# A change to a kernel

A Trainium2 kernel in raw Bass. Each change is traced through the code before it is run; then its result is given, and at the end why.

## The inputs

From the reference program:

~~~python
D_MODEL = 1024
BATCH = 1
SEQ = 256
DEPTH = 2
DEC_BATCH = 8
DEC_SEQ = 4
PAST_LEN = 2048
PAGE_SIZE = 128
N_META = 16
CONV_WIDTH = 31
D_CONV = D_MODEL
N_HEADS = D_MODEL // 64
QK_NOPE = 64
QK_ROPE = 32
V_HEAD = 64
KV_LORA = 4 * QK_NOPE
Q_LORA = D_MODEL // 2
ROPE_BASE = 10000.0
Q_BLOCK = 128
D_FF = 2816
N_EXPERTS = 8
TOP_K = 2
D_EXPERT = 7 * D_MODEL // 2
N_CONV_LAYERS = (DEPTH + 1) // 2
N_ATTN_LAYERS = DEPTH // 2
N_DENSE_LAYERS = (DEPTH + 1) // 2
N_MOE_LAYERS = DEPTH // 2
ALPHA = (2.0 * DEPTH) ** 0.25
BETA = (8.0 * DEPTH) ** -0.25
SM_SCALE = (QK_NOPE + QK_ROPE) ** -0.5
LN_EPS = 1e-5
RMS_EPS = 1e-6
kernel_name = 'conformer_mla_hybrid_decode_step'
~~~

The reference program's inputs, by name, type and shape:

~~~text
x_prompt: float32 [1, 256, 1024]
x_sample: float32 [8, 4, 1024]
state_conv: float32 [1, 8, 30, 1024]
cache_ckv: float32 [1, 160, 128, 256]
cache_krope: float32 [1, 160, 128, 32]
page_table: int32 [8, 16]
meta_tokens: float32 [16, 1024]
conv_w_in: float32 [1, 1024, 2048]
conv_b_in: float32 [1, 2048]
conv_w_dw: float32 [1, 31, 1024]
conv_b_dw: float32 [1, 1024]
conv_ln_g: float32 [1, 1024]
conv_ln_b: float32 [1, 1024]
conv_w_out: float32 [1, 1024, 1024]
mla_w_in: float32 [1, 1024, 800]
mla_g_q: float32 [1, 512]
mla_g_kv: float32 [1, 256]
mla_w_uq: float32 [1, 512, 16, 96]
mla_w_uk: float32 [1, 256, 16, 64]
mla_w_uv: float32 [1, 256, 16, 64]
mla_w_out: float32 [1, 16, 64, 1024]
ffn_w_gu: float32 [1, 1024, 5632]
ffn_w_down: float32 [1, 2816, 1024]
moe_w_router: float32 [1, 1024, 8]
moe_w_gu: float32 [1, 8, 1024, 7168]
moe_w_down: float32 [1, 8, 3584, 1024]
ln_g: float32 [2, 2, 1024]
ln_b: float32 [2, 2, 1024]
~~~

## The kernel

This version passes the check below. Parts that the changes do not touch are left out, as marked.

~~~python
from contextlib import ExitStack
import numpy as np
import concourse.bass as bass
from concourse import mybir
F32 = mybir.dt.float32
F32R = mybir.dt.float32r
I32 = mybir.dt.int32
ALU = mybir.AluOpType
ACT = mybir.ActivationFunctionType
AX = mybir.AxisListType.X
P = 128
D = 1024
DC = D // P
SEQ, N_META, DEC_B, DEC_T = 256, 16, 8, 4
T_P = SEQ + N_META
T_S = DEC_B * DEC_T
T = T_P + T_S
PAST, PAGE = 2048, 128
PAGES = PAST // PAGE
TAPS = 31
HIST = TAPS - 1
HEADS, NOPE, ROPE, VH = 16, 64, 32, 64
LORA, QLORA = 256, 512
RC = LORA // P
# ... lines 25 to 28 left out
ALPHA = (2.0 * DEPTH) ** 0.25
SM_SCALE = (NOPE + ROPE) ** -0.5
LN_EPS, RMS_EPS = 1e-5, 1e-6
NEG = -1e30
TB = [(0, P), (P, P), (2 * P, T - 2 * P)]
TAIL0 = 2 * P
TAIL = T - TAIL0
QT = T_P - TAIL0
PE_TAPS = 15
DIAGS = 28
# ... lines 39 to 63 left out
        order.extend((kind, s, part) for part in range(2 * HALVES[s]))
# ... lines 65 to 100 left out
        before = phases[n - 1] if n else None
# ... lines 102 to 149 left out
def rope_tables():
    half = ROPE // 2
# ... lines 152 to 157 left out
def build(nc, x_prompt, x_sample, state_conv, cache_ckv, cache_krope, page_table, meta_tokens,
# ... lines 159 to 166 left out
    def place(name, off, shape, dt=F32):
        size = int(np.prod(shape[1:])) * 4
        assert base + off + size <= limit, (name, off, size)
        return nc.alloc_sbuf_tensor_at(name, shape, dt, offset=base + off)
    def sem(name):
        return ctx.enter_context(nc.semaphore(name))
    class Region:
        def __init__(self, start, end):
            self.at, self.end = start, end
        def __call__(self, name, shape, dt=F32):
            t = place(name, self.at, shape, dt)
            self.at += int(np.prod(shape[1:])) * 4
            self.at = -(-self.at // 32) * 32
            assert self.at <= self.end, (name, self.at, self.end)
            return t
    KB = 1024
    ACTV = T * DC * 4
# ... lines 184 to 187 left out
    A0 = 96 * KB
# ... lines 189 to 196 left out
    ident = cst("ident", [P, P])
    ones = cst("ones", [P, P])
    before = cst("before", [P, P])
    rstd = cst("rstd", [P, T])
# ... lines 201 to 223 left out
    diag = cv("diag", [P, DIAGS, P])
# ... lines 225 to 236 left out
    causal_s = at_("causal_s", [P, HEADS, DEC_T])
# ... lines 238 to 248 left out
    qlt = at_("qlt", [P, RC, HEADS, TAIL])
    qrt = at_("qrt", [P, HEADS, TAIL])
    kt = at_("kt", [P, 2, 4, LORA])
    key_f = at_("key_f", [P, QT])
    row_f = at_("row_f", [P, 1])
    tailq = [kt[:, 1, 2 * i:2 * i + 2].rearrange("p a (b n) -> p (a b) n", b=2)[:, 0:RC + 1] for i in range(2)]
    cq = Region(cq_at, LIM)
# ... lines 256 to 258 left out
    rms_kv = place("rms_kv", A0 + 3 * ACTV + 8 * KB, [P, T])[:]
    wuk = kt[:].rearrange("p a b r -> p (a b r)").rearrange("p (c n) -> p c n", c=RC)
    pa = Region(A0 + 3 * ACTV, Z0)
# ... lines 262 to 265 left out
    sc = place("sc", 48 * KB + third, [P, 2, 2, 3 * P])
    pT = place("pT", 72 * KB + third, [P, 2, 2, 3 * P])
    kvn = [place("kvn0", A0 + ACTV, [P, PAGES, LORA]), place("kvn1", A0 + 3 * ACTV, [P, PAGES, LORA])]
    krn = [place("krn0", A0 + ACTV + PAGES * LORA * 4, [P, PAGES, ROPE]),
           place("krn1", A0 + 3 * ACTV + PAGES * LORA * 4, [P, PAGES, ROPE])]
    NQ = HEADS * DEC_T
# ... lines 272 to 293 stand in the diff
    w_rt = mo("w_rt", [P, DC, NEXP])
    lt8 = mo("lt8", [P, NEXP, NEXP])
    cmp_ = mo("cmp_", [P, MAX_JOBS, NEXP])
    cmp2 = mo("cmp2", [P, NEXP, NEXP])
    place_ab = mo("place_ab", [P, 2, 3, NEXP])
    gt8 = mo("gt8", [P, 3, NEXP, NEXP])
# ... lines 300 to 358 left out
    ps = ctx.enter_context(nc.psum_tensor("ps", [P, 8, 512], F32))
# ... lines 360 to 402 left out
    attc = sem("attc")
# ... lines 404 to 419 left out
    mla_pe = sem("mla_pe")
    mla_dve = sem("mla_dve")
    mla_act = sem("mla_act")
    p_k, p_kc, p_vr, p_vrc, p_ql, p_qc, p_sc, p_sm, p_ex, p_nm, p_tr, p_pt, p_pv, p_v, p_vc = [
        sem("pa_" + n) for n in ("keys", "keys_copied", "value_rows", "value_rows_copied", "qlat", "qcopied", "scores", "max", "exp",
# ... lines 425 to 433 stand in the diff
    rt_act = sem("rt_act")
    rt_const = sem("rt_const")
    table_ready = sem("table_ready")
    m_g, m_gh, m_gl, m_sg, m_h, m_hT, m_hTc, m_hTl, m_yc = [
        sem("mo_" + n) for n in ("rows_turned", "g_hi", "g_lo", "silu", "h", "h_t", "hT_hi", "hT_lo", "y_copied")]
    f_gt, f_gh, f_gl, f_sm, f_sp, f_hm, f_hp, f_t, f_th, f_tl, f_ts, f_fl = [
# ... lines 440 to 513 left out
    def split_copies(u, out, src):
# ... lines 515 to 519 left out
        if U_UQ <= u < U_MOUT:
# ... lines 521 to 523 left out
            for c in range(4):
                res.append((o[:, c, 0:256].rearrange("p (h d) -> p h d", h=4), s[:, c, :, 0:NOPE]))
                res.append((o[:, c, 256:384].rearrange("p (h d) -> p h d", h=4), s[:, c, :, NOPE:NOPE + ROPE]))
                sw = o[:, c, 384:512].rearrange("p (h b d) -> p h b d", h=4, b=2)
# ... lines 528 to 539 left out
    def tail_values(to, i):
        a, q = divmod(i, 2)
        rows = slice(VH * a, VH * a + VH)
        return to[rows, q:DC:2, TAIL0:T], ps[rows, q + 4 * a, 0:4 * TAIL].rearrange("p (i t) -> p i t", t=TAIL)
    def score_banks(j):
        return 2 + 2 * (j % 2)
    def turned(s):
# ... lines 547 to 552 stand in the diff
        return max([q for q in range(k) if raw_place(q) == raw_place(k)], default=None)
    def first_raw(k):
        i = raw_place(k)
        return raw[:, i] if i < RAW else raw_more[i - RAW][:]
    def first_ready(k):
# ... lines 558 to 576 left out
        return bass.AP(tensor=a.tensor, offset=a.offset, ap=[a.ap[0], [HIST + DEC_T, DEC_B], [1, DEC_T], [1, TAPS]])
# ... lines 578 to 583 left out
    def _(sp):
# ... lines 585 to 594 left out
        half = HIST * 4
        for b in range(2):
            sp.dma_start(hist[0:half, b], state_conv[0, 4 * b:4 * b + 4].rearrange("s t d -> (s t) d")).then_inc(hist_ld, 16)
# ... lines 598 to 612 left out
        def fetch(numbers, b):
            for p, pg in enumerate(numbers):
                sp.dma_start(kvn[b][:, p, :], cache_ckv[0, bass.ds(pg, 1)].rearrange("a k r -> k (a r)")
                             ).then_inc(kv_ready[b][p // 4], 16)
# ... lines 617 to 629 left out
        with sp.Fori(1, DEC_B // 2) as it:
            for b in range(2):
                numbers = page_numbers(it * 2 + b)
                sp.wait_ge(s_pv, it * 2 + (b - 1))
# ... lines 634 to 654 left out
        for k, (kind, x, s, part) in enumerate(FIRST_UNITS):
# ... lines 656 to 770 left out
    def _(act):
        own = [0]
        def chain(ins):
            own[0] += 1
            ins.then_inc(act_own, 1)
            act.wait_ge(act_own, own[0])
# ... lines 777 to 787 left out
        def split(u, it=None, late=False):
# ... lines 789 to 823 left out
        for m in range(8):
# ... lines 825 to 828 left out
            nc.scalar.activation(gate[:, m % 2], ps[:, group_bank(G_CIN + m) + 1, 0:T], ACT.Sigmoid,
                                 bias=b_in[:, DC + m:DC + m + 1]).then_inc(gate_ready, 1)
# ... lines 831 to 837 left out
        def root(n):
            squares(n, (DC - 2, DC - 1))
            act.wait_ge(ln_ready, ln_base(n + 1))
            nc.scalar.activation(rstd[:], rstd[:], ACT.Sqrt, bias=eps[:, 0:1]).then_inc(ln_std, 1)
        def layer_norm(n, out, func, g, b):
            root(n)
            for c in range(DC):
                act.wait_ge(ln_scaled, DC * n + c + 1)
                nc.scalar.activation(out[:, c], work[:, c], func, scale=g(c), bias=b(c))
                nc.scalar.activation(x_hi[:, c], work[:, c], func, scale=g(c), bias=b(c)).then_inc(ln_hi, 1)
# ... lines 848 to 850 left out
        for i in range(4):
            split(U_COUT + i + AHEAD)
            if i == 1:
                act.wait_ge(edge_copied, 1)
                act.dma_start(new_conv_p[0, 0], edge[HALF:HALF + HIST, 0]).then_inc(edge_out, 16)
                for s_ in range(DEC_B):
                    act.dma_start(new_conv_s[0, s_, HIST - DEC_T:HIST], edge[DEC_T * s_:DEC_T * s_ + DEC_T, 1]).then_inc(edge_out, 16)
        squares(1, range(DC - 2))
        layer_norm(1, xres, ACT.Identity, lambda c: lng[:, 0, c:c + 1], lambda c: lnb[:, 0, c:c + 1])
        def gate_silu(r, it=0):
# ... lines 861 to 887 left out
        nc.scalar.activation(rstd[:], ps[:, 6, 0:T], ACT.Sqrt, scale=1.0 / QLORA, bias=eps[:, 1:2]).then_inc(rms_rt, 1)
        act.wait_ge(group_free, G_MIN + 3)
        nc.scalar.activation(sq[:, 4:6], ckvT[:], ACT.Square).then_inc(mla_act, 1)
        for c in range(4):
            act.wait_ge(mla_dve, c + 1)
            nc.scalar.activation(cq_hi[:, c], cq_f[:, c], ACT.Copy, scale=g_q[:, c:c + 1])
            nc.scalar.activation(cq_f[:, c], cq_f[:, c], ACT.Copy, scale=g_q[:, c:c + 1]).then_inc(cq_hi_done, 1)
        act.wait_ge(mla_pe, 2)
        nc.scalar.activation(rms_kv, ps[:, 7, 0:T], ACT.Sqrt, scale=1.0 / LORA, bias=eps[:, 1:2]).then_inc(rms_rt, 1)
# ... lines 897 to 911 left out
        act.dma_start(new_ckv_p[0, 0, TAIL0:T_P], ckvN[0:QT, 2]).then_inc(stores, 16)
        act.dma_start(new_kr_p[0, 0, TAIL0:T_P], krN[0:QT, 2]).then_inc(stores, 16)
        act.dma_start(new_ckv_s[0].rearrange("b t r -> (b t) r"), ckvN[QT:TAIL, 2]).then_inc(stores, 16)
        act.dma_start(new_kr_s[0].rearrange("b t r -> (b t) r"), krN[QT:TAIL, 2]).then_inc(stores, 16)
        for i in range(1, 4):
            split(U_UQ + i + AHEAD)
        def soft(j):
# ... lines 919 to 922 left out
            for a in range(2):
                for o, c0, c1 in ((0, 0, P), (1, P, 3 * P)) if j < PAIRS else ((0, 0, T_P),):
                    last = nc.scalar.activation(sc[:, b, a, c0:c1], ps[:, score_banks(j) + a, c0:c1], ACT.Exp, scale=SM_SCALE,
                                                bias=pst[:, b, 1, a, o:o + 1], accum_out=pst[:, b, 2, a, o:o + 1])
            last.then_inc(p_ex, 1)
        def pt_copy(j):
# ... lines 929 to 931 left out
            nc.scalar.activation(pT[:, j % 2], ps[:, 0:2, 0:3 * P], ACT.Copy).then_inc(p_pt, 1)
        act.wait_ge(mla_pe, 4)
        for q, bank in enumerate(WUK_BANKS):
            last = nc.scalar.activation(wukT[:, 2 * q:2 * q + 2], ps[:, bank, :].rearrange("p (j r) -> p j r", j=2), ACT.Copy)
        last.then_inc(mla_act, 1)
        for q, bank in enumerate(K_BANKS):
            act.wait_ge(p_k, q + 1)
            nc.scalar.activation(kn_[:, 2 * q:2 * q + 2].rearrange("p a n -> p (a n)"), ps[:, bank, :], ACT.Copy).then_inc(p_kc, 1)
        for n in range(2):
            act.wait_ge(p_ql, n + 1)
            for a in range(2):
                last = nc.scalar.activation(qlt[:, :, 8 * n + a:8 * n + 8:2, :], ps[:, 2 + 2 * n + a, 0:8 * TAIL].rearrange(
                    "p (c h t) -> p c h t", c=RC, h=4), ACT.Copy)
            last.then_inc(p_qc, 1)
        for j in range(PAIRS + 3):
            if j <= PAIRS:
                soft(j)
            if j == 0:
                for q, bank in enumerate(K_BANKS):
                    act.wait_ge(p_vr, q + 1)
# ... lines 952 to 991 stand in the diff
            nc.scalar.activation(x_hi[:, 2 * q:2 * q + 2, 0:TAIL0], qnT[:, 2 * q:2 * q + 2, 0:TAIL0], ACT.Copy).then_inc(ln_hi, 1)
        act.wait_ge(p_v, 1)
        for i in range(4):
            at, of = tail_values(x_hi, i)
            nc.scalar.activation(at, of, ACT.Copy).then_inc(ln_hi, 1)
# ... lines 997 to 1000 left out
        for c in range(DC):
            act.wait_ge(ln_scaled, DC * 3 + c + 1)
            nc.scalar.activation(xres[:, c], work[:, c], ACT.Identity, scale=lng[:, 2, c:c + 1], bias=lnb[:, 2, c:c + 1]
                                 ).then_inc(ln_hi, 1)
        act.wait_ge(stores, 9 * 16)
        for i in range(6):
# ... lines 1007 to 1010 left out
            nc.scalar.activation(xt[0:n, b, 512 * hf:512 * hf + 512], ps[0:n, ROW_BANKS[i], :], ACT.Copy).then_inc(rt_act, 1)
        act.wait_ge(rt_dve, 1)
        nc.scalar.activation(tk[:, 3], tk[:, 2], ACT.Exp).then_inc(rt_act, 1)
        def y_out(j):
            act.wait_ge(unit_used, j * JOB_UNITS + (FIRST_JOBS * JOB_UNITS + U_MOE))
            act.wait_ge(y_st, j * 16 + ZERO_STORES * 16)
            nc.scalar.activation(y_row[:], ps[:, 4:6, :].rearrange("p b n -> p (b n)"), ACT.Copy).then_inc(m_yc, 1)
            act.wait_ge(m_yc, j + 1)
            act.dma_start(rows_out[bass.ds(j * SLOTS + PLACES, SLOTS)], y_row[:]).then_inc(y_st, 16)
        def rows_upper(n, bank):
            act.wait_ge(m_g, n)
            nc.scalar.activation(g_hi[:], ps[:, bank:bank + 2, :].rearrange("p b (c s) -> p (b c) s", s=SLOTS), ACT.Copy).then_inc(m_gh, 1)
        def split_moe(k, j):
# ... lines 1024 to 1026 left out
            nc.scalar.activation(w_hi[:, u % SPLIT], raw[:, u % RAW], ACT.Copy).then_inc(hi_done, 1)
        def split_first(k):
# ... lines 1029 to 1031 left out
            nc.scalar.activation(w_hi[:, n % F_SPLIT], first_raw(k), ACT.Copy).then_inc(hi_done, 1)
        def gathered_upper(c):
# ... lines 1034 to 1036 left out
            nc.scalar.activation(g_s[:, :, c], of[:, 0:FIRST_JOBS * HALF].rearrange("p (x n) -> p x n", x=FIRST_JOBS), ACT.Copy).then_inc(f_gh, 1)
# ... lines 1038 to 1043 left out
        for k in range(len(FIRST_UNITS) + 1):
# ... lines 1045 to 1063 left out
            if e in LAST_DOWNS:
# ... lines 1065 to 1069 left out
                nc.scalar.activation(y_s[x], ps[:, 6 if x == "H" else 7, :], ACT.Copy).then_inc(f_fl, 1)
# ... lines 1071 to 1075 left out
            if e in TURNS and e != ROWS_AFTER:
                x, s = TURNS[e]
                act.wait_ge(f_t, len([q for q in TURNS if q <= e]))
                if x == "H":
                    nc.scalar.activation(hT_hi[:, 0:4], ps[:, 2, :].rearrange("p (c s) -> p c s", s=SLOTS), ACT.Copy)
                    nc.scalar.activation(hT_x[:], ps[:, 3, 0:256].rearrange("p (c s) -> p c s", s=SLOTS), ACT.Copy).then_inc(f_th, 1)
# ... lines 1082 to 1084 left out
        def job(j, last=False):
            for k in range(JOB_UNITS):
# ... lines 1087 to 1097 left out
                if k - 1 in TURN_AFTER:
# ... lines 1099 to 1101 left out
                    nc.scalar.activation(hT_hi[:, to], of, ACT.Copy).then_inc(m_hTc, 1)
                if k - 1 == NEXT_AFTER and not last:
                    rows_upper(j + 2, 6)
                if k - 1 == NEXT_AFTER and last:
                    act.wait_ge(last_pe, 1)
                    nc.scalar.activation(comb[:], ps[:, 6, 0:3 * P], ACT.Copy).then_inc(last_act, 1)
        with act.Fori(0, last_job) as j:
            job(j)
        act.dma_start(gbc[:], ln_g[1, 1:2].broadcast_to([P, D])).then_inc(fin_ld, 16)
# ... lines 1111 to 1126 left out
    def _(v):
        V = nc.vector
        n_own = [0]
        def mark(ins):
            n_own[0] += 1
            ins.then_inc(dve, 1)
        def settle():
            v.wait_ge(dve, n_own[0])
        def chain(ins):
            mark(ins)
            settle()
        def split(u, it=None, late=False):
# ... lines 1139 to 1278 left out
        def ffn_h(r, it=0):
# ... lines 1280 to 1291 left out
            V.tensor_tensor(ls, htmp[:, r % 2], hs.bitcast(F32), ALU.subtract).then_inc(h_split, 1)
# ... lines 1293 to 1315 left out
        for c in range(4):
            V.tensor_tensor(cq_f[:, c], cq_f[:, c], rstd[:], ALU.mult).then_inc(mla_dve, 1)
        for c in range(4):
            v.wait_ge(cq_hi_done, c + 1)
            V.tensor_tensor(cq_lo[:, c], cq_f[:, c], cq_hi[:, c].bitcast(F32), ALU.subtract).then_inc(cq_lo_done, 1)
# ... lines 1321 to 1332 left out
        V.tensor_tensor(ckvT[:], ckvT[:], rms_kv.unsqueeze(1).broadcast_to([P, RC, T]), ALU.mult).then_inc(mla_dve, 1)
# ... lines 1334 to 1343 left out
        v.wait_ge(attc, 7)
# ... lines 1345 to 1347 left out
        def maxima_of(j):
# ... lines 1349 to 1361 left out
            V.tensor_scalar(neg, top, -SM_SCALE, None, ALU.mult).then_inc(p_sm, 1)
        def norm(j):
# ... lines 1364 to 1366 left out
            if j < PAIRS:
# ... lines 1368 to 1370 left out
                V.tensor_tensor(blocks, blocks, inv.unsqueeze(3).broadcast_to([P, 2, 3, P]), ALU.mult).then_inc(p_nm, 1)
            else:
                chain(V.reciprocal(inv[:, :, 0], total[:, :, 0]))
                row = sc[:, b, :, 0:T_P]
                V.tensor_tensor(row, row, inv[:, :, 0:1].broadcast_to([P, 2, T_P]), ALU.mult).then_inc(p_nm, 1)
# ... lines 1376 to 1378 left out
        def tail_queries():
            v.wait_ge(p_qc, 2)
            v.wait_ge(qrt_ld, 16 * 16)
            for i in range(2):
                for c in range(RC):
                    V.tensor_copy(tailq[i][:, c].rearrange("p (h q) -> p h q", h=8), qlt[:, c, 8 * i:8 * i + 8, 0:QT])
                V.tensor_copy(tailq[i][:, RC].rearrange("p (h q) -> p h q", h=8), qrt[:, 8 * i:8 * i + 8, 0:QT]).then_inc(tail_ready, 1)
# ... lines 1386 to 1395 left out
        for j in range(PAIRS - 2, PAIRS):
            v_copy(j)
        v.wait_ge(p_pv, PAIRS + 1)
        for i in range(2):
            last = V.tensor_copy(qlt[:, :, 8 * i:8 * i + 8, 0:QT], ps[:, 6 + i, 0:RC * P].rearrange("p (c h q) -> p c h q", c=RC, h=8))
# ... lines 1401 to 1415 stand in the diff
                V.tensor_scalar(kn[b][:, c], ckvT[:, c, bass.ds(s * DEC_T + T_P, DEC_T)], 1.0, None, ALU.mult)
            V.tensor_scalar(kn[b][:, RC], krT[:, bass.ds(s * DEC_T + T_P, DEC_T)], 1.0, None, ALU.mult)
            for p in range(4):
# ... lines 1419 to 1513 stand in the diff
            at, of = tail_values(x_lo, i)
            V.tensor_tensor(at, of, tail_values(x_hi, i)[0].bitcast(F32), ALU.subtract).then_inc(x_split, 1)
        split(U_MOUT + 1, late=True)
        for i in range(4):
            split(U_MOUT + i + AHEAD)
# ... lines 1519 to 1522 left out
        def acc_start(b):
            n = TB[b][1]
            ins = V.tensor_scalar(acc[0:n, b], xt[0:n, b], ALPHA, None, ALU.mult)
            if b == 2:
                ins.then_inc(rt_dve, 1)
        def rows_lower_part(b):
            n = TB[b][1]
            v.wait_ge(rt_act, 2 * b + 2)
            V.tensor_tensor(xt_lo[0:n, b], xt[0:n, b], xt_hi[0:n, b].bitcast(F32), ALU.subtract).then_inc(rows_lo, 1)
# ... lines 1532 to 1554 left out
        V.tensor_tensor(tk[:, 2], tk[:, 1], tk[:, 0], ALU.subtract).then_inc(rt_dve, 1)
# ... lines 1556 to 1560 left out
        chain(V.scalar_tensor_tensor(out=key, in0=counts, scalar=float(NEXP), in1=eidx[:], op0=ALU.mult, op1=ALU.subtract))
# ... lines 1562 to 1569 left out
        mark(V.scalar_tensor_tensor(out=over, in0=sign, scalar=-float(HALF), in1=counts, op0=ALU.mult, op1=ALU.add))
# ... lines 1571 to 1573 left out
        mark(V.scalar_tensor_tensor(out=first_row, in0=rank_e, scalar=-float(NEXP - len(SMALL)), in1=light, op0=ALU.add, op1=ALU.mult))
        chain(V.tensor_scalar(limit_, sign, float(HALF), float(SLOTS), ALU.mult, ALU.add))
        mark(V.scalar_tensor_tensor(out=jobs[:], in0=over, scalar=float(SLOTS), in1=more, op0=ALU.is_gt, op1=ALU.add))
        mark(V.scalar_tensor_tensor(out=first_row, in0=heavy, scalar=float(len(SMALL)), in1=first_row, op0=ALU.mult, op1=ALU.add))
        chain(V.scalar_tensor_tensor(out=key, in0=plain, scalar=float(4 * T), in1=limit_, op0=ALU.mult, op1=ALU.add))
# ... lines 1579 to 1586 left out
        chain(V.scalar_tensor_tensor(out=first_row, in0=first_row, scalar=float(HALF), in1=dyn, op0=ALU.mult, op1=ALU.add))
# ... lines 1588 to 1623 left out
        def split_moe(k, j):
            u = U_MOE + k
            v.wait_ge(hi_done, j * JOB_UNITS + (SPLIT_FIRST + u + 1))
            V.tensor_tensor(w_lo[:, u % SPLIT], raw[:, u % RAW], w_hi[:, u % SPLIT].bitcast(F32), ALU.subtract).then_inc(lo_done, 1)
        def split_first(k):
            n = SPLIT_NO[k]
            v.wait_ge(hi_done, U_MOE + n + 1)
            V.tensor_tensor(w_lo[:, n % F_SPLIT], first_raw(k), w_hi[:, n % F_SPLIT].bitcast(F32), ALU.subtract).then_inc(lo_done, 1)
# ... lines 1632 to 1688 left out
        def job(j, last=False):
# ... lines 1690 to 1749 left out
    def _(pe):
# ... lines 1751 to 1754 left out
        def linear(u, g, nk, layout, xh, xl, it=None, first=True, last=True, free=True, chunks=None, arrive=False):
            off = 0 if it is None else it * 6
# ... lines 1757 to 1773 left out
        X = (lambda k: x_hi[:, k], lambda k: x_lo[:, k])
# ... lines 1775 to 1795 left out
        def idle(n, bank):
            for _ in range(n):
                nc.tensor.matmul(ps[:, bank, :], idle_w[:], idle_w[:].unsqueeze(1).broadcast_to([P, 4, P]), start=True, stop=True,
                                 skip_group_check=True)
# ... lines 1800 to 1808 left out
        def taps(m):
# ... lines 1810 to 1814 left out
            for t in range(PE_TAPS):
# ... lines 1816 to 1818 left out
                nc.tensor.matmul(ps[:, 6 + m % 2, 0:T_P], d, u_p[:, m, t:t + T_P], start=t == 0, stop=t == PE_TAPS - 1,
                                 skip_group_check=True).then_inc(diag_used, 1)
# ... lines 1821 to 1872 left out
        for c in range(DC):
            cs = slice(P * (c % 4), P * (c % 4) + P)
            nc.tensor.matmul(ps[HALF:HALF + HIST, 6 + c // 4, cs], u_p[:, c, T_P:T_P + HIST], ident[:], start=True, stop=True,
                             skip_group_check=True)
# ... lines 1877 to 1966 left out
        def scores(j):
# ... lines 1968 to 2003 left out
        def pv(j):
# ... lines 2005 to 2016 left out
        def tail_pv():
            pe.wait_ge(p_pt, PAIRS + 1)
            pe.wait_ge(p_vc, PAIRS)
            for i in range(2):
                for c in range(RC):
                    for t, nk in enumerate((P, P, QT)):
                        m = nc.tensor.matmul(ps[:, 6 + i, P * c:P * c + P], ckvN[0:nk, t, P * c:P * c + P],
                                             pT[0:nk, PAIRS % 2, i, P * t:P * t + P], start=t == 0, stop=t == 2, skip_group_check=True)
# ... lines 2025 to 2027 left out
        for j in range(PAIRS + 4):
            if j < PAIRS:
                scores(j)
# ... lines 2031 to 2034 left out
            if 2 <= j < PAIRS + 3:
                turn(j - 2)
            if j >= 3:
                if j - 3 < PAIRS:
                    pv(j - 3)
# ... lines 2040 to 2133 stand in the diff
        for h in range(HEADS):
            r0 = VH * (h % 2)
            bank, c0 = (h % 4) // 2 + 4 * (h % 2), TAIL * (h // 4)
            for c in range(RC):
                m = nc.tensor.matmul(ps[r0:r0 + VH, bank, c0:c0 + TAIL], wuv[:, c, VH * h:VH * h + VH], qlt[:, c, h],
                                     start=c == 0, stop=c == RC - 1, skip_group_check=True)
        m.then_inc(p_v, 1)
        idle(5, 3)
# ... lines 2142 to 2265 left out
        for kind, x, s, part in FIRST_SEQ:
# ... lines 2267 to 2294 left out
        def job(j, last=False):
# ... lines 2296 to 2379 left out
~~~

## The check

Each version is built for the chip and then run in the instruction-level simulator with its race detector on. The run must end, and the outputs must be finite and agree with the reference within bounds. A version can fail by a data race, a semaphore race, a deadlock, NaN or inf, wrong values, a read of memory that it has not written, or a refusal by the build. The simulator fills memory that was never written with NaN and refuses most reads of bytes that still belong to an earlier tile. The race detector takes semaphore waits and drains, with what follows from them, as order. Queue order serves between TensorE's matmuls and transposes, except in the row-tile case below; on another engine it does not order a compute instruction's write after an earlier compute instruction's read, whatever the distance. It also counts as data races, when nothing orders them, two engines on one PSUM bank and 32-partition quadrant, reads included; two matmuls from different row tiles of one tiling mode into one bank and quadrant; and two Pool instructions in which different Q7 cores both read or both write the same 16 partitions, the cores being counted from each operand's start partition. A wait on an engine's compute instruction covers its earlier compute instructions. Most reads of SBUF or PSUM bytes last written under another tensor's name are refused, padding included.

## Change 1, to the kernel above

~~~diff
--- before.py
+++ after.py
@@ -272,22 +272,28 @@
     sa = Region(wukT_at, cq_at)
     sb_ = Region(qrT_at, wukT_at)
     sc_ = Region(Z, causal_t_at)
-    ss = [sa("ss0", [P, PAGES, NQ]), sb_("ss1", [P, PAGES, NQ])]
-    kr4 = sa("kr4", [P, 2, P])
     qs = [sa("qs0", [P, RC, NQ]), sc_("qs1", [P, RC, NQ])]
     qsr = [sa("qsr0", [P, 4, NQ]), sc_("qsr1", [P, 4, NQ])]
     kn = [sa("kn0", [P, RC + 1, DEC_T]), sc_("kn1", [P, RC + 1, DEC_T])]
-    knN = [rstd[:, 0:LORA + 2], sc_("knN1", [P, LORA + 2])]
-    sn = [sa("sn0", [P, NQ]), sc_("sn1", [P, NQ])]
-    mx = [sa("mx0", [P, 2 * NQ]), sc_("mx1", [P, 2 * NQ])]
+    knN = [rstd[:, 0:LORA], sc_("knN1", [P, LORA])]
     dg = [sa("dg0", [P, NQ]), sc_("dg1", [P, NQ])]
-    m1 = [sa("m10", [P, 1]), sc_("m11", [P, 1])]
-    sw = Region(48 * KB, 96 * KB)
-    v_hi = [sw("v_hi0", [P, PAGES, LORA + 2], F32R), sw("v_hi1", [P, PAGES, LORA + 2], F32R)]
-    v_lo = [place("v_lo0", A0 + ACTV, [P, PAGES, LORA], F32R), place("v_lo1", A0 + 3 * ACTV, [P, PAGES, LORA], F32R)]
-    pp = sw("pp", [P, PAGES, 2 * NQ], F32R)
-    o_sb = sw("o_sb", [P, LORA + 2])
-    fold = sw("fold", [P, NQ])
+    kT = place("kT", 48 * KB, [P, 4, RC, 4 * P])
+    sp_ = Region(64 * KB, 72 * KB)
+    p_s = sp_("p_s", [P, 2, 4 * P])
+    p_t = sp_("p_t", [P, 2 * 4, P])
+    sm = Region(88 * KB, 96 * KB)
+    krT4 = sm("krT4", [P, 4, P])
+    o_sb = sm("o_sb", [P, LORA + 1])
+    fold = sm("fold", [P, NQ])
+    swap_ = sm("swap_", [P, P])
+    mask_q = sm("mask_q", [P, DEC_T])
+    pn_s = sm("pn_s", [P, DEC_T])
+    pn_t = sm("pn_t", [P, NQ])
+    sn = [sm(f"sn{b}", [P, DEC_T]) for b in range(2)]
+    mx3 = [sm(f"mx3_{b}", [P, 3]) for b in range(2)]
+    mx = [sm(f"mx{b}", [P, 1]) for b in range(2)]
+    minus_mx = [sm(f"minus_mx{b}", [P, 1]) for b in range(2)]
+    p_sums = [sm(f"p_sums{b}", [P, 2]) for b in range(2)]
     mo = Region(Z, LIM)
     xt = mo("xt", [P, 3, D])
     acc = mo("acc", [P, 3, D])
@@ -425,9 +431,10 @@
                                  "normed", "transposed", "ptcopied", "pv", "v", "vcopied")]
     kv_ready = [[sem(f"kv_ready{b}_{g}") for g in range(4)] for b in range(2)]
     kr_ready = [[sem(f"kr_ready{b}_{g}") for g in range(4)] for b in range(2)]
-    s_q, s_t, s_kt, s_sc, s_mt, s_dg, s_mb, s_sh, s_ex, s_vh, s_vl, s_pl, s_oc, s_fin, s_st, s_pv, s_free, s_kn = [
-        sem("sa_" + n) for n in ("q_copied", "k_transposed", "kt_copied", "scores", "max_t", "diag", "max_bc",
-                                 "shifted", "exp", "v_hi", "v_lo", "p_lo", "o_copied", "o_turned", "settled", "pv", "seq_done", "kr_copied")]
+    s_q, s_t, s_ka, s_kd, s_kn, s_nw, s_sc, s_mx, s_sw, s_nb, s_ex, s_pt, s_pn, s_pa, s_pd, s_pv, s_oc, s_fin, s_free = [
+        sem("sa_" + n) for n in ("queries", "keys_turned", "keys_copied_act", "keys_copied_dve", "bank_2_copied", "new_turned", "scores", "max",
+                                 "max_swapped", "max_of_both", "exp", "p_turned", "new_p_turned", "p_copied_act", "p_copied_dve", "pv", "o_copied",
+                                 "o_turned", "seq_done")]
     rt_pe = sem("rt_pe")
     rt_dve = sem("rt_dve")
     rt_logits = sem("rt_logits")
@@ -547,6 +554,15 @@
         if s < STEPS - 1:
             return slice(0, 8), ps[:, 6:8, :].rearrange("p b (c s) -> p (b c) s", s=SLOTS)
         return slice(8, 12), ps[:, 0, :].rearrange("p (c s) -> p c s", s=SLOTS)
+    def pages_at(s, i):
+        return (3, 6)[s % 2] + i
+    O_BANK, SWAP_AT, NEW_AT, MASK_AT = 5, 384, 256, 264
+    def new_copied(s):
+        return 4 * s if s else 1
+    def kr_copied(s, i):
+        return new_copied(s) + 1 + i * (2 if s else 1)
+    def pn_copied(s):
+        return new_copied(s + 1) + 2
     def raw_place(k):
         return k % F_RAW if k < SWITCH else (U_MOE + k) % RAW
     def last_in_place(k):
@@ -952,40 +968,38 @@
                     nc.scalar.activation(vn[:, q // 2, 512 * (q % 2):512 * (q % 2) + 512], ps[:, bank, :], ACT.Copy).then_inc(p_vrc, 1)
             if j >= 2:
                 pt_copy(j - 2)
-        def k_copy(s, b, g):
-            act.wait_ge(s_t, s * 4 + (g + 1))
-            if not isinstance(s, int) or s * 4 + g >= 2:
-                act.wait_ge(s_sc, s * 4 + (g - 1))
-            for c in range(2):
-                last = nc.scalar.activation(kt[:, g % 2, 2 * c:2 * c + 2], ps[:, c, 0:512].rearrange(
-                    "p (a r) -> p a r", a=2), ACT.Copy)
-            last.then_inc(s_kt, 1)
-        def v_upper(b, g):
-            nc.scalar.activation(v_hi[b][:, 4 * g:4 * g + 4, 0:LORA], kvn[b][:, 4 * g:4 * g + 4], ACT.Copy).then_inc(s_vh, 1)
-        def exps(s, b):
-            act.wait_ge(s_sh, s + 1)
-            nc.scalar.activation(pp[:, :, 0:NQ], ss[b][:], ACT.Exp, scale=SM_SCALE)
-            nc.scalar.activation(ss[b][:], ss[b][:], ACT.Exp, scale=SM_SCALE)
-            nc.scalar.activation(sn[b][0:DEC_T, :], sn[b][0:DEC_T, :], ACT.Exp, scale=SM_SCALE).then_inc(s_ex, 1)
-        def sample(s, b):
-            k_copy(s, b, 0)
-            k_copy(s, b, 1)
-            v_upper(b, 0)
-            exps(s - 1, 1 - b)
-            v_upper(b, 1)
-            k_copy(s, b, 2)
-            v_upper(b, 2)
-            k_copy(s, b, 3)
-            v_upper(b, 3)
+        def key_copy(s, g):
+            act.wait_ge(s_t, s * 4 + g + 1)
+            if s >= 1:
+                act.wait_ge(s_sc, 2 * (s - 1) + g // 2 + 1)
+            nc.scalar.activation(kT[:, g, 0], ps[:, 0, :], ACT.Copy).then_inc(s_ka, 1)
+        def exps(s):
+            b = s % 2
+            act.wait_ge(s_nb, s + 1)
+            if s >= 1:
+                act.wait_ge(s_pt, s)
+            nc.scalar.activation(p_s[:], ps[:, pages_at(s, 0):pages_at(s, 0) + 2, :], ACT.Exp, scale=SM_SCALE, bias=minus_mx[b][:, 0:1],
+                                 accum_out=p_sums[b][:, 0:1])
+            nc.scalar.activation(pn_s[0:NQ], sn[b][0:NQ], ACT.Exp, scale=SM_SCALE, bias=minus_mx[b][0:NQ, 0:1],
+                                 accum_out=p_sums[b][0:NQ, 1:2]).then_inc(s_ex, 1)
+        def p_copy(s):
+            act.wait_ge(s_pt, s + 1)
+            if s >= 1:
+                act.wait_ge(s_pv, s)
+            nc.scalar.activation(p_t[:, 4:8], ps[:, pages_at(s, 1), :].rearrange("p (t q) -> p t q", q=P), ACT.Copy).then_inc(s_pa, 1)
         for g in range(4):
-            k_copy(0, 0, g)
-            v_upper(0, g)
-        with act.Fori(0, (DEC_B - 2) // 2) as it:
-            sample(it * 2 + 1, 1)
-            sample(it * 2 + 2, 0)
-        sample(DEC_B - 1, 1)
-        exps(DEC_B - 1, 1)
+            key_copy(0, g)
+        for s in range(1, DEC_B):
+            key_copy(s, 0)
+            exps(s - 1)
+            key_copy(s, 1)
+            p_copy(s - 1)
+            key_copy(s, 2)
+            key_copy(s, 3)
+        exps(DEC_B - 1)
+        p_copy(DEC_B - 1)
         act.wait_ge(s_pv, DEC_B - 1)
+        act.wait_ge(s_sc, 2 * DEC_B)
         for i in range(AHEAD):
             split(U_MOUT + i, late=True)
         for q in range(DC // 2):
@@ -1401,15 +1415,9 @@
         last.then_inc(p_vc, 1)
         for b in range(2):
             mark(V.memset(qsr[b][:], 0.0))
-            mark(V.memset(mx[b][:, NQ:2 * NQ], 0.0))
         settle()
-        cnt = [0]
         def heads(ap):
             return ap.rearrange("p (h t) -> p h t", h=HEADS)
-        def done(ins, off):
-            cnt[0] += 1
-            ins.then_inc(s_st, 1)
-            v.wait_ge(s_st, off + cnt[0])
         def queries(s, b):
             for c in range(RC):
                 V.tensor_scalar(heads(qs[b][:, c]), qlt[:, c, :, bass.ds(s * DEC_T + QT, DEC_T)], 1.0, None, ALU.mult)
@@ -1419,95 +1427,105 @@
                 rs = slice(32 * p, 32 * p + 32)
                 last = V.tensor_scalar(heads(qsr[b][rs, p]), qrt[rs, :, bass.ds(s * DEC_T + QT, DEC_T)], 1.0, None, ALU.mult)
             last.then_inc(s_q, 1)
-        def kr_copy(s, g):
-            v.wait_ge(s_t, s * 4 + (g + 1))
-            if not isinstance(s, int) or s * 4 + g >= 2:
-                v.wait_ge(s_sc, s * 4 + (g - 1))
-            V.tensor_copy(kr4[:, g % 2], ps[:, 2, 0:P]).then_inc(s_kn, 1)
-        def pages_of(b):
-            return ps[:, 3:5, :] if b == 0 else ps[:, 6:8, :]
-        def new_keys(s, b):
-            v.wait_ge(s_t, s * 4 + 1)
-            V.tensor_copy(knN[b][0:DEC_T, 0:LORA], ps[0:DEC_T, 2, P:P + LORA])
-            V.tensor_tensor(sn[b][0:DEC_T], ps[0:DEC_T, 2, 384:384 + NQ],
-                            causal_s[0:DEC_T].rearrange("p h t -> p (h t)"), ALU.add)
-        def v_lower(s, b, g):
-            v.wait_ge(s_vh, s * 4 + (g + 1))
-            part = slice(4 * g, 4 * g + 4)
-            V.tensor_tensor(v_lo[b][:, part], kvn[b][:, part], v_hi[b][:, part, 0:LORA].bitcast(F32), ALU.subtract).then_inc(s_vl, 1)
-        def maxima(s, b, off):
-            v.wait_ge(s_sc, s * 4 + 4)
-            done(V.reduce_max(mx[b][:, 0:NQ], pages_of(b).rearrange("p b (g q) -> p q (b g)", q=NQ), AX), off)
-            V.tensor_tensor(mx[b][0:DEC_T, 0:NQ], mx[b][0:DEC_T, 0:NQ], sn[b][0:DEC_T], ALU.max).then_inc(s_mt, 1)
-        def diagonal(s, b, off):
-            v.wait_ge(s_dg, s * 2 + 1)
-            done(V.reduce_max(m1[b][0:NQ], ps[0:NQ, 5, 3 * P:4 * P], AX), off)
-            V.tensor_scalar(dg[b][0:NQ], ident[0:NQ, 0:NQ], m1[b][0:NQ, 0:1], None, ALU.mult).then_inc(s_mb, 1)
-        def subtract(s, b, off):
-            v.wait_ge(s_dg, s * 2 + 2)
-            done(V.tensor_copy(dg[b][:], ps[:, 5, 320:320 + NQ]), off)
-            V.tensor_tensor(ss[b][:].rearrange("p (b g) q -> p b g q", b=2), pages_of(b).rearrange("p b (g q) -> p b g q", q=NQ),
-                            dg[b][:].unsqueeze(1).unsqueeze(1).broadcast_to([P, 2, 8, NQ]), ALU.subtract)
-            V.tensor_tensor(sn[b][0:DEC_T], sn[b][0:DEC_T], dg[b][0:DEC_T], ALU.subtract).then_inc(s_sh, 1)
-        def p_lower(s, b):
-            v.wait_ge(s_ex, s + 1)
-            V.tensor_tensor(pp[:, :, NQ:2 * NQ], ss[b][:], pp[:, :, 0:NQ].bitcast(F32), ALU.subtract).then_inc(s_pl, 1)
+        def key_copy(s, g):
+            v.wait_ge(s_t, s * 4 + g + 1)
+            if s >= 1:
+                v.wait_ge(s_sc, 2 * (s - 1) + g // 2 + 1)
+            V.tensor_copy(kT[:, g, 1], ps[:, 1, :]).then_inc(s_kd, 1)
+        def kr_copy(s, i):
+            v.wait_ge(s_t, s * 4 + 2 * i + 2)
+            if s >= 1:
+                v.wait_ge(s_sc, 2 * (s - 1) + i + 1)
+            V.tensor_copy(krT4[:, 2 * i:2 * i + 2], ps[:, 2, 0:2 * P].rearrange("p (g k) -> p g k", k=P)).then_inc(s_kn, 1)
+        def new_keys(s):
+            b = s % 2
+            v.wait_ge(s_nw, s + 1)
+            if s == 0:
+                chain(V.tensor_copy(mask_q[0:NQ], ps[0:NQ, 2, MASK_AT:MASK_AT + DEC_T]))
+            mark(V.tensor_copy(knN[b][0:DEC_T, 0:LORA], ps[0:DEC_T, 2, 0:LORA]))
+            V.tensor_tensor(sn[b][0:NQ], ps[0:NQ, 2, NEW_AT:NEW_AT + DEC_T], mask_q[0:NQ], ALU.add).then_inc(s_kn, 1)
+            v.wait_ge(s_kn, new_copied(s))
+            mark(V.reduce_max(mx3[b][0:NQ, 2:3], sn[b][0:NQ], AX))
+        def maxima(s, i):
+            b = s % 2
+            v.wait_ge(s_sc, 2 * s + i + 1)
+            mark(V.reduce_max(mx3[b][:, i:i + 1], ps[:, pages_at(s, i), :], AX))
+            if i == 1:
+                settle()
+                V.reduce_max(mx[b][:], mx3[b][:], AX).then_inc(s_mx, 1)
+        def max_of_both(s):
+            b = s % 2
+            v.wait_ge(s_sw, s + 1)
+            V.tensor_scalar(minus_mx[b][:], ps[:, O_BANK, SWAP_AT:SWAP_AT + 1], mx[b][:, 0:1], -SM_SCALE, ALU.max, ALU.mult).then_inc(s_nb, 1)
+        def p_copy(s):
+            v.wait_ge(s_pt, s + 1)
+            if s >= 1:
+                v.wait_ge(s_pv, s)
+            V.tensor_copy(p_t[:, 0:4], ps[:, pages_at(s, 0), :].rearrange("p (t q) -> p t q", q=P)).then_inc(s_pd, 1)
+        def new_p_copy(s):
+            v.wait_ge(s_pn, s + 1)
+            V.tensor_copy(pn_t[0:DEC_T], ps[0:DEC_T, 2, 0:NQ]).then_inc(s_kn, 1)
         def o_copy(s):
+            b = s % 2
             v.wait_ge(s_pv, s + 1)
-            V.tensor_copy(o_sb[:], ps[:, 5, 0:LORA + 2]).then_inc(s_oc, 1)
-        def finish(s, b, off):
+            V.tensor_copy(o_sb[:, 0:LORA], ps[:, O_BANK, 0:LORA])
+            V.tensor_tensor(o_sb[:, LORA:LORA + 1], p_sums[b][:, 0:1], p_sums[b][:, 1:2], ALU.add).then_inc(s_oc, 1)
+        def finish(s):
+            b = s % 2
             v.wait_ge(s_fin, s + 1)
-            done(V.reciprocal(dg[b][:], ps[:, 5, 2 * NQ:3 * NQ]), off)
+            chain(V.reciprocal(dg[b][:], ps[:, O_BANK, 2 * NQ:3 * NQ]))
             for c in range(RC):
-                last = V.tensor_tensor(qlt[:, c, :, bass.ds(s * DEC_T + QT, DEC_T)], heads(ps[:, 5, NQ * c:NQ * c + NQ]),
+                last = V.tensor_tensor(qlt[:, c, :, QT + s * DEC_T:QT + s * DEC_T + DEC_T], heads(ps[:, O_BANK, NQ * c:NQ * c + NQ]),
                                        heads(dg[b][:]), ALU.mult)
             last.then_inc(s_free, 1)
-        def sample(s, b, off, following=True):
-            maxima(s - 1, 1 - b, off)
-            new_keys(s, b)
+        queries(0, 0)
+        mark(V.tensor_tensor(fold[:], ident[:, 0:NQ], ident[:, NQ:2 * NQ], ALU.add))
+        mark(V.tensor_copy(swap_[:, 0:NQ], ident[:, NQ:2 * NQ]))
+        mark(V.tensor_copy(swap_[:, NQ:2 * NQ], ident[:, 0:NQ]))
+        mark(V.memset(pn_s[:], 0.0))
+        for b in range(2):
+            mark(V.memset(mx3[b][:], NEG))
+            mark(V.memset(p_sums[b][:], 0.0))
+        new_keys(0)
+        key_copy(0, 0)
+        key_copy(0, 1)
+        kr_copy(0, 0)
+        key_copy(0, 2)
+        maxima(0, 0)
+        queries(1, 1)
+        key_copy(0, 3)
+        kr_copy(0, 1)
+        new_keys(1)
+        for s in range(1, DEC_B):
+            maxima(s - 1, 1)
+            max_of_both(s - 1)
+            key_copy(s, 0)
+            key_copy(s, 1)
             kr_copy(s, 0)
-            diagonal(s - 1, 1 - b, off)
+            p_copy(s - 1)
+            if s >= 2:
+                finish(s - 2)
+            new_p_copy(s - 1)
+            key_copy(s, 2)
+            maxima(s, 0)
+            if s + 1 < DEC_B:
+                queries(s + 1, (s + 1) % 2)
+            key_copy(s, 3)
             kr_copy(s, 1)
-            subtract(s - 1, 1 - b, off)
-            v_lower(s, b, 0)
-            kr_copy(s, 2)
-            p_lower(s - 1, 1 - b)
-            v_lower(s, b, 1)
-            v_lower(s, b, 2)
             o_copy(s - 1)
-            kr_copy(s, 3)
-            v_lower(s, b, 3)
-            if following:
-                queries(s + 1, 1 - b)
-            finish(s - 1, 1 - b, off)
-        mark(V.tensor_tensor(fold[:], ident[:, 0:NQ], ident[:, NQ:2 * NQ], ALU.add))
-        for b in range(2):
-            mark(V.memset(v_hi[b][:, :, LORA:LORA + 2].bitcast(F32), 1.0))
-            mark(V.memset(knN[b][0:DEC_T, LORA:LORA + 2], 1.0))
-        settle()
-        queries(0, 0)
-        new_keys(0, 0)
-        for g in range(4):
-            kr_copy(0, g)
-            v_lower(0, 0, g)
-        queries(1, 1)
-        ROUND = 8
-        with v.Fori(0, (DEC_B - 2) // 2) as it:
-            sample(it * 2 + 1, 1, it * ROUND)
-            sample(it * 2 + 2, 0, it * ROUND)
-        assert cnt[0] == ROUND, cnt[0]
-        cnt[0] = ROUND * (DEC_B - 2) // 2
-        sample(DEC_B - 1, 1, 0, following=False)
-        maxima(DEC_B - 1, 1, 0)
-        diagonal(DEC_B - 1, 1, 0)
-        subtract(DEC_B - 1, 1, 0)
-        p_lower(DEC_B - 1, 1)
+            if s + 1 < DEC_B:
+                new_keys(s + 1)
+        maxima(DEC_B - 1, 1)
+        max_of_both(DEC_B - 1)
+        finish(DEC_B - 2)
+        new_p_copy(DEC_B - 1)
+        p_copy(DEC_B - 1)
         for q in range(DC // 2):
             v.wait_ge(ln_hi, DC * 3 + q + 1)
             V.tensor_tensor(x_lo[:, 2 * q:2 * q + 2, 0:TAIL0], qnT[:, 2 * q:2 * q + 2, 0:TAIL0],
                             x_hi[:, 2 * q:2 * q + 2, 0:TAIL0].bitcast(F32), ALU.subtract).then_inc(x_split, 1)
         o_copy(DEC_B - 1)
-        finish(DEC_B - 1, 1, 0)
+        finish(DEC_B - 1)
         split(U_MOUT, late=True)
         for i in range(4):
             v.wait_ge(ln_hi, DC * 3 + 4 + i + 1)
@@ -2040,94 +2058,123 @@
                 else:
                     tail_pv()
         pe.wait_ge(p_vc, PAIRS + 1)
-        def turn_keys(s, half, b, g):
-            if not isinstance(s, int) or s * 4 + g >= 1:
-                pe.wait_ge(s_kt, s * 4 + g)
-            pe.wait_ge(kv_ready[b][g], half * (16 * 4) + 16 * 4)
+        def turn_keys(s, g):
+            b, loads = s % 2, 64 * (s // 2 + 1)
+            if s * 4 + g >= 1:
+                pe.wait_ge(s_ka, s * 4 + g)
+                pe.wait_ge(s_kd, s * 4 + g)
+            pe.wait_ge(kv_ready[b][g], loads)
+            for c in range(RC):
+                for p in range(4):
+                    m = nc.tensor.transpose(ps[:, c, P * p:P * p + P], kvn[b][:, 4 * g + p, P * c:P * c + P], ident[:])
+            if g % 2:
+                pe.wait_ge(s_kn, new_copied(s) if g == 1 else kr_copied(s, 0) + (1 if s else 0))
+                for i in range(2):
+                    pe.wait_ge(kr_ready[b][g - 1 + i], loads)
+                    m = nc.tensor.transpose(ps[:, 2, P * i:P * i + P], krn[b][:, 4 * (g - 1 + i):4 * (g + i)].rearrange("p a r -> p (a r)"), ident[:])
+            m.then_inc(s_t, 1)
+        def new_scores(s):
+            b = s % 2
+            pe.wait_ge(s_q, s + 1)
+            if s == 0:
+                pe.wait_ge(attc, 7)
+                nc.tensor.transpose(ps[0:NQ, 2, MASK_AT:MASK_AT + DEC_T], causal_s[0:DEC_T].rearrange("p h t -> p (h t)"),
+                                    ident[0:DEC_T, 0:DEC_T])
+            else:
+                pe.wait_ge(s_kn, kr_copied(s - 1, 1))
+            out = ps[0:NQ, 2, NEW_AT:NEW_AT + DEC_T]
+            for c in range(RC):
+                nc.tensor.matmul(out, qs[b][:, c], kn[b][:, c], start=c == 0, stop=False, skip_group_check=True)
+            nc.tensor.matmul(out, qsr[b][:, 0], kn[b][:, RC], start=False, stop=True, skip_group_check=True)
+            for c in range(RC):
+                m = nc.tensor.transpose(ps[0:DEC_T, 2, P * c:P * c + P], kn[b][:, c], ident[:])
+            m.then_inc(s_nw, 1)
+        def page_scores(s, i):
+            b = s % 2
+            pe.wait_ge(s_ka, s * 4 + 2 * i + 2)
+            pe.wait_ge(s_kd, s * 4 + 2 * i + 2)
+            pe.wait_ge(s_kn, kr_copied(s, i))
+            if s >= 2:
+                pe.wait_ge(s_pa, s - 1)
+                pe.wait_ge(s_pd, s - 1)
+            for c in range(RC):
+                for h in range(2):
+                    nc.tensor.matmul(ps[NQ * h:NQ * h + NQ, pages_at(s, i), :], qs[b][:, c], kT[:, 2 * i + h, c], start=c == 0, stop=False,
+                                     skip_group_check=True)
             for p in range(4):
-                for c in range(RC):
-                    nc.tensor.transpose(ps[:, p // 2, 256 * (p % 2) + P * c:256 * (p % 2) + P * c + P],
-                                        kvn[b][:, 4 * g + p, P * c:P * c + P], ident[:])
-            if g == 0:
-                pe.wait_ge(s_q, s + 1)
-            if not isinstance(s, int) or s * 4 + g >= 1:
-                pe.wait_ge(s_kn, s * 4 + g)
-            if g == 0:
-                new_scores(b)
-            pe.wait_ge(kr_ready[b][g], half * (16 * 4) + 16 * 4)
-            nc.tensor.transpose(ps[:, 2, 0:P], krn[b][:, 4 * g:4 * g + 4].rearrange("p a r -> p (a r)"), ident[:]
-                                ).then_inc(s_t, 1)
-        def new_scores(b):
-            out = ps[0:DEC_T, 2, 384:384 + NQ]
-            for c in range(RC):
-                nc.tensor.matmul(out, kn[b][:, c], qs[b][:, c], start=c == 0, stop=False, skip_group_check=True)
-            nc.tensor.matmul(out, kn[b][:, RC], qsr[b][:, 0], start=False, stop=True, skip_group_check=True)
-            for c in range(RC):
-                nc.tensor.transpose(ps[0:DEC_T, 2, P + P * c:2 * P + P * c], kn[b][:, c], ident[:])
-        def page_scores(s, b, g):
-            pe.wait_ge(s_kt, s * 4 + (g + 1))
-            pe.wait_ge(s_kn, s * 4 + (g + 1))
-            bank = (3, 6)[b] + g // 2
-            q0 = 4 * NQ * (g % 2)
-            nc.tensor.matmul(ps[:, bank, q0:q0 + 4 * NQ], kr4[:, g % 2], qsr[b][:].rearrange("p a q -> p (a q)"), start=True, stop=False,
-                             skip_group_check=True)
+                for h in range(2):
+                    m = nc.tensor.matmul(ps[NQ * h:NQ * h + NQ, pages_at(s, i), P * p:P * p + P], qsr[b][:, p],
+                                         krT4[:, 2 * i + h], start=False, stop=True, skip_group_check=True)
+            m.then_inc(s_sc, 1)
+        def swap_maxima(s):
+            pe.wait_ge(s_mx, s + 1)
+            if s >= 1:
+                pe.wait_ge(s_oc, s)
+            nc.tensor.matmul(ps[:, O_BANK, SWAP_AT:SWAP_AT + 1], swap_[:], mx[s % 2][:], start=True, stop=True, skip_group_check=True
+                             ).then_inc(s_sw, 1)
+        def turn_p(s):
+            pe.wait_ge(s_ex, s + 1)
+            for t in range(8):
+                m = nc.tensor.transpose(ps[:, pages_at(s, t // 4), P * (t % 4):P * (t % 4) + P], p_s[:, t // 4, P * (t % 4):P * (t % 4) + P], ident[:])
+            m.then_inc(s_pt, 1)
+        def turn_new_p(s):
+            nc.tensor.transpose(ps[0:DEC_T, 2, 0:P], pn_s[:], ident[:]).then_inc(s_pn, 1)
+        def outputs(s, i):
+            b = s % 2
+            if i == 0:
+                pe.wait_ge(s_pd, s + 1)
+                if s >= 1:
+                    pe.wait_ge(s_free, s)
+            else:
+                pe.wait_ge(s_pa, s + 1)
+                pe.wait_ge(s_kn, pn_copied(s))
             for p in range(4):
-                out = ps[:, bank, q0 + NQ * p:q0 + NQ * p + NQ]
-                for c in range(RC):
-                    m = nc.tensor.matmul(out, kt[:, g % 2, p, P * c:P * c + P], qs[b][:, c], start=False, stop=c == RC - 1,
-                                         skip_group_check=True)
-            m.then_inc(s_sc, 1)
-        def turn_maxima(s, b):
-            if not isinstance(s, int) or s >= 1:
-                pe.wait_ge(s_free, s)
-            pe.wait_ge(s_mt, s + 1)
-            nc.tensor.transpose(ps[:, 5, 3 * P:4 * P], mx[b][:], ident[:]).then_inc(s_dg, 1)
-        def spread_maxima(s, b):
-            pe.wait_ge(s_mb, s + 1)
-            nc.tensor.matmul(ps[:, 5, 320:320 + NQ], ones[0:NQ], dg[b][0:NQ], start=True, stop=True, skip_group_check=True).then_inc(s_dg, 1)
-        def outputs(s, b):
-            pe.wait_ge(s_pl, s + 1)
-            pe.wait_ge(s_vl, s * 4 + 4)
-            for p in range(PAGES):
-                nc.tensor.matmul(ps[:, 5, 0:LORA + 2], pp[:, p], v_hi[b][:, p], start=p == 0, stop=False, skip_group_check=True)
-                nc.tensor.matmul(ps[0:NQ, 5, 0:LORA], pp[:, p, 0:NQ], v_lo[b][:, p], start=False, stop=False, skip_group_check=True)
-            nc.tensor.matmul(ps[0:NQ, 5, 0:LORA + 2], sn[b][0:DEC_T], knN[b][0:DEC_T], start=False, stop=True, skip_group_check=True
-                             ).then_inc(s_pv, 1)
+                for h in range(2):
+                    nc.tensor.matmul(ps[NQ * h:NQ * h + NQ, O_BANK, 0:LORA], p_t[:, 4 * i + p, NQ * h:NQ * h + NQ],
+                                     kvn[b][:, 4 * (2 * i + h) + p], start=i == 0 and p == 0, stop=h == 1 and i == 1 and p == 3,
+                                     skip_group_check=True)
+            if i == 1:
+                nc.tensor.matmul(ps[0:NQ, O_BANK, 0:LORA], pn_t[0:DEC_T], knN[b][0:DEC_T, 0:LORA], start=False, stop=True,
+                                 skip_group_check=True).then_inc(s_pv, 1)
         def turn_outputs(s):
             pe.wait_ge(s_oc, s + 1)
+            pe.wait_ge(s_nb, s + 2 if s < DEC_B - 1 else DEC_B)
             for c in range(RC):
-                nc.tensor.matmul(ps[:, 5, NQ * c:NQ * c + NQ], o_sb[:, P * c:P * c + P], fold[:], start=True, stop=True, skip_group_check=True)
-            nc.tensor.matmul(ps[:, 5, 2 * NQ:3 * NQ], o_sb[:, LORA:LORA + 1].broadcast_to([P, P]), fold[:], start=True, stop=True,
+                nc.tensor.matmul(ps[:, O_BANK, NQ * c:NQ * c + NQ], o_sb[:, P * c:P * c + P], fold[:], start=True, stop=True, skip_group_check=True)
+            nc.tensor.matmul(ps[:, O_BANK, 2 * NQ:3 * NQ], o_sb[:, LORA:LORA + 1].broadcast_to([P, P]), fold[:], start=True, stop=True,
                              skip_group_check=True).then_inc(s_fin, 1)
-        def sample(s, half, b):
-            turn_keys(s, half, b, 0)
-            turn_maxima(s - 1, 1 - b)
-            turn_keys(s, half, b, 1)
-            spread_maxima(s - 1, 1 - b)
-            page_scores(s, b, 0)
-            turn_keys(s, half, b, 2)
-            page_scores(s, b, 1)
-            outputs(s - 1, 1 - b)
-            turn_keys(s, half, b, 3)
-            page_scores(s, b, 2)
-            turn_outputs(s - 1)
-            page_scores(s, b, 3)
-        turn_keys(0, 0, 0, 0)
-        for g in range(4):
-            if g < 3:
-                turn_keys(0, 0, 0, g + 1)
-            page_scores(0, 0, g)
-        sample(1, 0, 1)
-        sample(2, 1, 0)
-        with pe.Fori(1, (DEC_B - 2) // 2) as it:
-            sample(it * 2 + 1, it, 1)
-            sample(it * 2 + 2, it + 1, 0)
-        sample(DEC_B - 1, (DEC_B - 1) // 2, 1)
-        pe.wait_ge(s_ex, DEC_B - 1)
-        idle(5, 3)
-        turn_maxima(DEC_B - 1, 1)
-        spread_maxima(DEC_B - 1, 1)
-        idle(14, 3)
+        new_scores(0)
+        turn_keys(0, 0)
+        turn_keys(0, 1)
+        page_scores(0, 0)
+        turn_keys(0, 2)
+        turn_keys(0, 3)
+        new_scores(1)
+        page_scores(0, 1)
+        for s in range(1, DEC_B):
+            turn_keys(s, 0)
+            swap_maxima(s - 1)
+            turn_keys(s, 1)
+            if s >= 2:
+                turn_outputs(s - 2)
+            turn_p(s - 1)
+            page_scores(s, 0)
+            turn_new_p(s - 1)
+            turn_keys(s, 2)
+            outputs(s - 1, 0)
+            turn_keys(s, 3)
+            outputs(s - 1, 1)
+            if s + 1 < DEC_B:
+                new_scores(s + 1)
+            page_scores(s, 1)
+        swap_maxima(DEC_B - 1)
+        turn_outputs(DEC_B - 2)
+        idle(12, 0)
+        pe.wait_ge(s_ex, DEC_B)
+        turn_new_p(DEC_B - 1)
+        turn_p(DEC_B - 1)
+        idle(4, 0)
+        outputs(DEC_B - 1, 0)
         outputs(DEC_B - 1, 1)
         turn_outputs(DEC_B - 1)
         pe.wait_ge(s_free, DEC_B)
~~~

### Trace

1. Hunks in order.
   - Allocation: `ss`, `kr4`, `v_hi`, `v_lo`, `pp`, `m1` go. New are `kT` at 48 KB, `p_s`/`p_t` in 64–72 KB and a small region `sm` at 88–96 KB. `knN` loses two columns.
   - Semaphores: the `s_*` set is replaced. `s_kn` now counts bank 2 copies.
   - Helpers: `pages_at` (banks 3,4 or 6,7), `new_copied`, `kr_copied`, `pn_copied`.
   - ACT: `key_copy`, `exps`, `p_copy`, unrolled over eight sequences.
   - DVE: `key_copy`, `kr_copy`, `new_keys`, `maxima`, `max_of_both`, `p_copy`, `new_p_copy`, `o_copy`, `finish`.
   - PE: `turn_keys`, `new_scores`, `page_scores`, `swap_maxima`, `turn_p`, `turn_new_p`, `outputs`, `turn_outputs`.

2. Space. `kT` takes 4·2·512·4 = 16384 bytes, 48–64 KB. `p_s` is 2·512·4 = 4096 bytes and `p_t` 8·128·4 = 4096 bytes, filling `sp_` to exactly 72 KB; the assertion allows equality. `sm` holds 2048 + 1056 (1028 padded) + 256 + 512 + 32 + 32 + 256, then ten small tiles of 32 bytes each: 4512 of 8192 bytes. It fits.

3. First writes. Does any read meet unwritten bytes? `pn_s` rows 64–127 are zeroed by `V.memset(pn_s[:], 0.0)`; `mx3` is set to `NEG` and `p_sums` to 0.0, so column 2 of `mx3` and column 1 of `p_sums` are defined on the upper 64 rows. `swap_` and `fold` come from `ident`. `mask_q[0:NQ]` is copied before `sn` uses it, behind a `chain`. `settle()` in `maxima(s, 1)` covers the marks. All are written under their own names.

4. Bank 2 on the PE side. `turn_keys(s, 1)` writes columns 0:256 after `new_copied(s)`, so `knN` and `sn` have been taken. `turn_new_p(s-1)` follows `page_scores(s, 0)`, which waited on `kr_copied(s, 0)`. `turn_keys(s, 3)` waits on that value plus one, the new-p copy. `new_scores(s)` waits on `kr_copied(s-1, 1)`. Every PE write to the bank follows the last DVE read, provided the constants match the real count.

5. The count of `s_kn`. Its increments are one each in `new_keys`, `kr_copy` and `new_p_copy`, all on DVE. In issue order: `new_keys(0)` 1, `kr_copy(0,0)` 2, `kr_copy(0,1)` 3, `new_keys(1)` 4. Trip s=1: `kr_copy(1,0)` 5, `new_p_copy(0)` 6, `kr_copy(1,1)` 7, `new_keys(2)` 8. Helpers: `new_copied(0)`=1, `kr_copied(0,0)`=2, `kr_copied(0,1)`=3, `new_copied(1)`=4, `kr_copied(1,0)`=5, `pn_copied(0)`=4+2=6, `kr_copied(1,1)`=4+1+2=7. All agree. Middle trip s=4: 17, 18, 19, 20 against `kr_copied(4,0)`=17, `pn_copied(3)`=18, `kr_copied(4,1)`=19, `new_copied(5)`=20. Agreement again.

6. The last trip, s=7. `kr_copy(7,0)` makes 29, `new_p_copy(6)` 30 (`pn_copied(6)`=28+2=30), `kr_copy(7,1)` 31. `if s + 1 < DEC_B: new_keys(s + 1)` is false, so there is no `new_keys(8)`. After the loop DVE runs `new_p_copy(DEC_B - 1)`, which makes 32. There is no trip s=8, hence no `kr_copy(8,0)` either. The total is 8 + 16 + 8 = 32.

7. What does PE ask for at the end? `outputs(DEC_B - 1, 1)` runs `pe.wait_ge(s_kn, pn_copied(s))` with s=7. `pn_copied(7)` is `new_copied(8) + 2`, and `new_copied(8)` is 4·8 = 32, so the wait is for 34. `pn_copied` has no case for the last sequence, although `turn_outputs` does have one (`s + 2 if s < DEC_B - 1 else DEC_B`). The semaphore stops at 32.

8. Could a further increment come from elsewhere? Only these three functions increment `s_kn` in the printed lines, and the semaphore belonged to this block before the change. An increment in left-out lines would have to come from code that the change leaves alone, which the earlier exact counts do not need. Within the printed lines PE stays at this wait. DVE then waits in `o_copy(7)` on `s_pv` 8, which only that `outputs` call supplies, and ACT's later `p_v` wait also depends on PE. Nothing releases the cycle.

9. Is an earlier stall possible? In trip s, `swap_maxima(s-1)` needs `s_mx`, from DVE's `maxima(s-1,1)`, whose `s_sc` is already signalled. `exps(s-1)` needs `s_nb`. `turn_outputs(s-2)` needs `s_oc` = s-1 from the preceding trip and `s_nb` = s. `turn_p` needs `s_ex`, then `page_scores(s,0)` needs `kr_copied(s,0)`, which DVE does before `p_copy(s-1)`. In the prologue, `new_scores(1)` waits for 3, made by `kr_copy(0,1)`, which follows `maxima(0,0)` on `s_sc` 1. Each advances, and the final trip reaches step 7.

10. Races before that point. Bank 5: `swap_maxima(s)` waits on `s_oc` = s, so the output sums have been read before its start flag clears bits; `outputs(s, 0)` waits on `s_free` = s, so the preceding `finish` has read. The Trainium skill states that `first_mm` clears bits over the bank and the written quadrants, so the h=0 and h=1 starts (partitions 0–63 and 64–127) do not disturb each other. The score banks are rewritten by `page_scores(s)` only after `s_pa` and `s_pd` of s-2, and by `turn_p` only after `s_ex`, which itself follows both maxima. `p_s` is guarded by `s_pt`, `p_t` by `s_pv`, and `kT` by `s_sc`. `idle(12, 0)` writes bank 0 after `page_scores(7,1)` waited for 32 on both copy semaphores. These close.

11. Operands. `V.tensor_scalar` in `max_of_both` has one PSUM tensor and a `[P, 1]` SBUF scalar, within the skill's one-PSUM-input limit for VectorE. `accum_out` and the `bias` pointer are plain ScalarE forms.

12. Weighing. No race, unwritten read or refusal appears in the printed lines ahead of the end of the block. The shortfall of step 7 is certain on every schedule: a wait for 34 against a final count of 32. The forecast is that the run stops with PE waiting in the last `outputs` call.

Verdict before the run: it deadlocks (chance of passing: 3 in 100).

### Result

The version deadlocked.

~~~text
DeadlockException: Deadlock detected!
simulate(): machine quiescent with 56 timeline(s) still parked — deadlock:
  core 0 I-12823: parked on SemWait { wait: SyncWait { sync_type: semaphore, id: 196, ant_name: Some("sa_bank_2_copied"), wait_mode: sem_ge_imm, wait_value: Some(34), wait_reg: None }, receive_overhead_ns: 29 }
  core 0 I-1543: parked on SemWait { wait: SyncWait { sync_type: semaphore, id: 238, ant_name: Some("ranked"), wait_mode: sem_ge_imm, wait_value: Some(1), wait_reg: None }, receive_overhead_ns: 0 }
  core 0 I-4367: parked on SemWait { wait: SyncWait { sync_type: semaphore, id: 136, ant_name: Some("x_split"), wait_mode: sem_ge_imm, wait_value: Some(32), wait_reg: None }, receive_overhead_ns: 8 }
[cut]
~~~

## Trying a fix

Step 7 already found this fault: the message parks I-12823 on sa_bank_2_copied, the name of s_kn, at 34, which is pn_copied(7), while step 6 counts 32. A repair has to give the last sequence its own case in pn_copied; the other helpers match their counts.

~~~diff
--- before.py
+++ after.py
@@ -563,5 +563,5 @@
         return new_copied(s) + 1 + i * (2 if s else 1)
     def pn_copied(s):
-        return new_copied(s + 1) + 2
+        return new_copied(s + 1) + (2 if s < DEC_B - 1 else 0)
     def raw_place(k):
         return k % F_RAW if k < SWITCH else (U_MOE + k) % RAW
~~~

For s = 7 the wait becomes 32, which is exactly the increment of new_p_copy(7), so pn_t is written before PE reads it; the other sequences keep their values. No space, semaphore or write changes. The remaining risk is a fault behind the old stop: the last outputs and turn_outputs, bank 5 before finish(7), or an overlap of the new tiles with left-out placements. The printed waits there appear to close. Chance of passing: 83 in 100.

The patched version passed the check.

The run confirms that the wait of 32 is reachable and that nothing behind the old stop fails in the simulator; the patched version was not run on a chip. The patch cures the fault: the last wait still covers the copy into `pn_t`. It adds no order beyond that and gives up no part of the change. No other printed helper needs mending.

## Why change 1 failed

The deciding rule is arithmetic in the code: a wait for at least a count can pass only if the increments issued add up to at least that count. Before the change each sequence raised `s_kn` four times, once per `kr_copy`, and waits such as `s * 4 + (g + 1)` stayed within the sequence's own increments.

A chip would hang too (not run): the Trainium skill's page on debugging hangs lists unsatisfiable semaphore waits as a cause.

The trace in hindsight. Steps 6 and 7 decided it, and both hold. Step 8 left a doubt about increments in left-out lines; the parked wait shows that none lifted the count far enough. Step 9's claim that no earlier stall occurs agrees with PE parked at that last wait. Of the races closed in step 10, the patched version, which differs in one expression, met none in the simulator.

To carry over. When a loop's semaphore targets are computed by a formula that counts the next trip's increments, evaluate it for the last trip, where those increments are not issued, and compare with the total number of increments.
